# Two-layer trunk with attention, gated linear attention, convolution and feed-forward parts

A Trainium2 kernel in Tile, and a series of changes to it. Each change is traced through the code, then its result is given.

The kernel runs two layers whose `fm` and `tm` products are formed, for each chunk of the contraction, from three TensorE matmuls over hi and lo parts of the operands, with weights fetched by `wload` through the "raw", "whi" and "wlo" tiles. PSUM is divided by tag into four "mm", two "tr" and two "sd" banks, and the SBUF tiles made by `T` take slots from the counts in `BUFS`. Python generators for attention, for the linear-attention heads and for the end of the convolution stand in the list `bg`, and `step` advances the first two of them between weight groups, so their instructions are interleaved with the projections. Tile derives the semaphores from the accesses to each tile and gives a slot at a tile's first write, in code order within a tag. Branch results are summed through a DRAM buffer, with `mgold` reading back the sum of the earlier branches.

## The inputs

The reference program's inputs, by name, type and shape:

~~~text
x: float32 [1, 256, 1024]
c: float32 [1, 1024]
ctx: float32 [1, 256, 1024]
c_ctx: float32 [1024]
w_ada: float32 [2, 1024, 6144]
b_ada: float32 [2, 6144]
w_in: float32 [2, 1024, 9760]
q_norm: float32 [2, 128]
k_norm: float32 [2, 128]
w_att_o: float32 [2, 1024, 1024]
gla_w_a2: float32 [2, 2, 16, 512]
gla_b_a: float32 [2, 2, 512]
gla_norm: float32 [2, 256]
w_gla_o: float32 [2, 1024, 1024]
conv_w_dw: float32 [2, 31, 1, 1024]
conv_b_dw: float32 [2, 1024]
conv_ln_g: float32 [2, 1024]
conv_ln_b: float32 [2, 1024]
w_conv_o: float32 [2, 1024, 1024]
w_out: float32 [2, 1024, 1024]
ln1_g: float32 [2, 1024]
ln1_b: float32 [2, 1024]
w_ff_gate: float32 [2, 1024, 2816]
w_ff_up: float32 [2, 1024, 2816]
w_ff_down: float32 [2, 2816, 1024]
ln2_g: float32 [2, 1024]
ln2_b: float32 [2, 1024]
~~~

## The kernel

This version passes the check below. Parts that the changes do not touch are left out, as marked.

~~~python
import math
import numpy as np
import concourse.bacc as bacc
import concourse.bass as bass
import concourse.tile as tile
from concourse import mybir
from concourse.bass_utils import run_bass_kernel_spmd
from concourse.masks import make_identity
F32 = mybir.dt.float32
F32R = mybir.dt.float32r
U8 = mybir.dt.uint8
BF16 = mybir.dt.bfloat16
AF = mybir.ActivationFunctionType
ALU = mybir.AluOpType
AX = mybir.AxisListType
DEPTH = 2
D = 1024
KC = 8
NH = 8
HD = 128
GH = 4
CW = 31
DFF = 2816
FC = DFF // 128
ALPHA = (2.0 * DEPTH) ** 0.25
EPS = 1e-6
QSCALE = 128 ** -0.5
CONV_LAG = (2500, 2500)
NX_GLU, NX_FF = 2, 3
LEVELS = (1, 2, 4, 8, 16, 32, 64)
OFF = {1: 0, 2: 256, 4: 384, 8: 448, 16: 480, 32: 496, 64: 504, 128: 508}
NSUM = 510
FM_KG, FM_QG, FM_R, FM_GA, FM_GG, FM_GATE = 0, 4, 8, 16, 24, 32
C_TAP, C_CB, C_CG, C_CBETA, C_BA, C_GN, C_QN, C_KN, NCOL = 0, 248, 256, 264, 272, 280, 282, 283, 284
def cap(t, off, dims):
    a = t[:]
    return bass.AP(tensor=a.tensor, offset=a.offset + off, ap=[list(a.ap[0])] + [list(d) for d in dims])
def win(y, sel, off):
    return cap(y, sel.start * 271 + off, [[271, sel.stop - sel.start], [1, 256]])
class Trunk:
    BUFS = dict(hl=32, y=8, qt=8, kv=2, g=6, raw=3, whi=3, wlo=2, t4=4, tA=3, tB=5, pt=2, S=4, h1=4, sm=32, st=6,
                mc=3, half=1, cacc=1, jk=1)
    def __init__(self, nc, tc, I, O, pool, psum, cpool):
        self.nc, self.tc, self.I, self.O = nc, tc, I, O
        self.pool, self.psum, self.cpool = pool, psum, cpool
        self.n = 0
        self.fenced = self.lastmm = None
        self.bg = []
    def nm(self, s):
        self.n += 1
        return f"{s}_{self.n}"
    def T(self, tag, shape, dt=F32, name=None):
        return self.pool.tile(shape, dt, tag=tag, bufs=self.BUFS[tag], name=self.nm(name or tag))
    def PS(self, tag, shape=(128, 512)):
        return self.psum.tile(list(shape), F32, tag=tag, bufs=dict(mm=4, tr=2, sd=2)[tag], name=self.nm(tag))
    def step(self, n=1):
        for _ in range(n):
            for g in self.bg[:2]:
                try:
                    next(g)
                except StopIteration:
                    self.bg.remove(g)
    def rstd(self, out, in_, mul, add, n):
        nc = self.nc
        t = self.T("sm", [128, 4])
        if mul is None:
            nc.gpsimd.tensor_scalar(out=t[:, :n], in0=in_, scalar1=add, scalar2=None, op0=ALU.add)
        else:
            nc.gpsimd.tensor_scalar(out=t[:, :n], in0=in_, scalar1=mul, scalar2=add, op0=ALU.mult, op1=ALU.add)
        nc.gpsimd.tensor_tensor(out=out, in0=t[:, :n], in1=self.mhalf.to_broadcast([128, n]), op=ALU.pow)
    def split(self, hi, lo, src, eng=None):
        nc = self.nc
        nc.scalar.activation(out=hi, in_=src, func=AF.Copy)
        (eng or nc.vector).tensor_tensor(out=lo, in0=src, in1=hi.bitcast(F32), op=ALU.subtract)
    def wload(self, src, n=1024):
        nc, tc = self.nc, self.tc
        with tc.high_priority(offset=3000):
            raw = self.T("raw", [128, 1024])
            nc.sync.dma_start(out=raw[:, :n], in_=src)
            hi = self.T("whi", [128, 1024], F32R)
            lo = self.T("wlo", [128, 1024], F32R)
            self.split(hi[:, :n], lo[:, :n], raw[:, :n])
        return hi, lo
    def after(self, i, name):
        self.tc.add_manual_dep(i.ins, name, mybir.DependencyInfo(
            mybir.DependencyClass.NoSync, mybir.DependencyReason.DATA), reason="order")
    def mm(self, *a, **k):
        i = self.nc.tensor.matmul(*a, **k)
        if self.fenced is not None:
            self.after(i, self.fenced)
            self.fenced = None
        self.lastmm = i.ins.name
    def fence(self):
        self.fenced = self.lastmm
    def mm3(self, ps, w, xs, first, last):
        (wh, wl), (xh, xl) = w, xs
        mm = self.mm
        mm(ps, wh, xh, start=first, stop=False)
        mm(ps, wh, xl, start=False, stop=False)
        mm(ps, wl, xh, start=False, stop=last)
    def fm(self, src, ps, mov, m=128):
        hi, lo = self.wload(src, KC * m)
        for k in range(KC):
            s = slice(k * m, (k + 1) * m)
            self.mm3(ps, (hi[:, s], lo[:, s]), mov[k], k == 0, k == KC - 1)
    def tm(self, srcs, stat, tiles, ncol=512, pss=None):
        pss = [self.PS("mm") for _ in tiles]
        nk = 2 * len(srcs)
        for j, src in enumerate(srcs):
            hi, lo = self.wload(src, 2 * ncol)
            for i, t in enumerate(tiles):
                for kk in range(2):
                    k = 2 * j + kk
                    s = slice(kk * ncol, (kk + 1) * ncol)
                    xh, xl = stat(t, k)
                    mm = self.mm
                    o = pss[i][:, :ncol]
                    mm(o, xh, hi[:, s], start=(k == 0), stop=False)
                    mm(o, xh, lo[:, s], start=False, stop=False)
                    mm(o, xl, hi[:, s], start=False, stop=(k == nk - 1))
            self.step()
        return pss
    def consts(self):
        nc, I, cp = self.nc, self.I, self.cpool
        def C(name, shape, dt=F32):
            return cp.tile(shape, dt, name=name)
# ... lines 127 to 139 left out
    def load_consts(self):
        nc, I = self.nc, self.I
        mf = self.T("t4", [128, len(LEVELS), 128], name="mf")
        nc.sync.dma_start(out=mf, in_=I["masks"])
        nc.vector.tensor_copy(self.masks, mf)
    def layer_consts(self, l):
        nc, I = self.nc, self.I
        cols = self.cpool.tile([128, NCOL], F32, tag="cols", bufs=1, name=self.nm("cols"))
# ... lines 148 to 160 left out
    def silu_c(self):
        nc = self.nc
        c = self.T("tB", [128, KC, 32])
        nc.sync.dma_start(out=c, in_=self.I["cc"])
        t = self.T("tB", [128, KC, 32])
        nc.scalar.activation(out=t, in_=c, func=AF.Tanh, scale=0.5)
        nc.vector.tensor_scalar(out=t, in0=t, scalar1=0.5, scalar2=0.5, op0=ALU.mult, op1=ALU.add)
        nc.vector.tensor_tensor(out=self.sc, in0=t, in1=c, op=ALU.mult)
    def ada_gen(self, l, r, res):
# ... lines 170 to 207 left out
        yield
    def stats(self, st):
        nc = self.nc
        mv = self.T("sm", [128, 2])
        nc.vector.bn_aggr(out=mv, in_=st)
        rs = self.T("sm", [128, 1])
        self.rstd(rs, mv[:, 1:2], None, EPS, 1)
        return mv, rs
# ... lines 216 to 233 left out
    def k_proc(self, t, ps, rope):
        nc = self.nc
        ss = self.T("sm", [128, 2])
        for v in range(2):
            jk = self.T("jk", [128, 128], BF16)
            nc.scalar.activation(out=jk, in_=ps[:, v * 128:(v + 1) * 128], func=AF.Square,
                                 accum_out=ss[:, v:v + 1])
        rk = self.T("sm", [128, 2])
        self.rstd(rk, ss, 1.0 / HD, EPS, 2)
        nc.scalar.activation(out=self.v[:, t, :], in_=ps[:, 256:512], func=AF.Copy)
        kn = self.T("h1", [128, 2, 128], name="kn")
        nc.vector.tensor_tensor(out=kn, in0=ps[:, :256].rearrange("p (v d) -> p v d", v=2),
                                in1=rk.unsqueeze(2).to_broadcast([128, 2, 128]), op=ALU.mult)
        if rope:
            kr = self.T("h1", [128, 2, 128], name="kr")
            self.roped(kn, kr, self.rope[1][:, t], 2, nc.gpsimd)
            kn = kr
        tr = self.PS("tr", (128, 2, 128))
        for v in range(2):
            nc.tensor.transpose(tr[:, v, :], kn[:, v, :], self.ident)
        nc.scalar.activation(out=self.kT[:, :, t * 128:(t + 1) * 128], in_=tr, func=AF.Copy,
                             scale=1.0 if rope else self.col[:, C_KN:C_KN + 1])
    def roped(self, x, c, tab, n, eng):
        eng.tensor_tensor(out=c, in0=x, in1=tab[:, 0:1, :].to_broadcast([128, n, 128]), op=ALU.mult)
        eng.tensor_tensor(out=x, in0=x, in1=tab[:, 1:2, :].to_broadcast([128, n, 128]), op=ALU.mult)
        sw = x.rearrange("p n (i two) -> p n i two", two=2)
        cw = c.rearrange("p n (i two) -> p n i two", two=2)
        eng.tensor_tensor(out=cw, in0=cw, in1=sw[:, :, :, ::-1], op=ALU.add)
    def q_proc(self, t, n, ps, rope):
        nc = self.nc
        ss = self.T("sm", [128, 4])
        for h in range(4):
            jk = self.T("jk", [128, 128], BF16)
            nc.scalar.activation(out=jk, in_=ps[:, h * 128:(h + 1) * 128], func=AF.Square,
                                 accum_out=ss[:, h:h + 1])
        sc = self.cpool.tile([128, 4], F32, tag="qsc", bufs=16, name=self.nm("qsc"))
        self.rstd(sc, ss, None, HD * EPS, 4)
        pv = ps.rearrange("p (h d) -> p h d", h=4)
        qr = self.T("tB", [128, 4, 128], name="qr")
        if rope:
            self.roped(pv, qr, self.rope[0][:, t], 4, nc.vector)
        else:
            nc.scalar.activation(out=qr, in_=pv, func=AF.Copy)
        tr = self.PS("tr", (128, 4, 128))
        for h in range(4):
            nc.tensor.transpose(tr[:, h, :], qr[:, h, :], self.ident)
        qT = self.T("qt", [128, 4, 128], name="qT")
        nc.scalar.activation(out=qT, in_=tr, func=AF.Copy, scale=1.0 if rope else self.col[:, C_QN:C_QN + 1])
        self.qT[(t, n)] = (qT, sc)
    def attend(self, st, n, oa, ntok):
        nc = self.nc
        ko = 0 if st == 0 else 256
        nk = 512 - ko
        nkc = nk // 128
        for hh in range(4):
            h = 4 * n + hh
            for tt in range(2):
                t = 2 * st + tt
                qT, sc = self.qT[(t, n)]
                ps = self.PS("sd")
                nc.tensor.matmul(ps[:, :nk], qT[:, hh, :], self.kT[:, n, ko:512], start=True, stop=True)
                mx = self.T("sm", [128, 1])
                nc.vector.tensor_reduce(out=mx, in_=ps[:, :nk], op=ALU.max, axis=AX.X)
                nb = self.T("sm", [128, 1])
                nc.vector.scalar_tensor_tensor(out=nb, in0=mx, scalar=-1.0, in1=sc[:, hh:hh + 1],
                                               op0=ALU.mult, op1=ALU.mult)
                P = self.T("tA", [128, 512], name="P")
                sm = self.T("sm", [128, 1])
                nc.scalar.activation(out=P[:, :nk], in_=ps[:, :nk], func=AF.Exp, scale=sc[:, hh:hh + 1], bias=nb,
                                     accum_out=sm)
                ri = self.T("sm", [128, 1])
                nc.vector.reciprocal(out=ri, in_=sm)
                nc.vector.tensor_scalar(out=P[:, :nk], in0=P[:, :nk], scalar1=ri, scalar2=None, op0=ALU.mult)
                tr = self.PS("tr", (128, 4, 128))
                for c in range(nkc):
                    nc.tensor.transpose(tr[:, c, :], P[:, c * 128:(c + 1) * 128], self.ident)
                pt = self.T("pt", [128, 4, 128], name="pt")
                nc.scalar.activation(out=pt[:, :nkc], in_=tr[:, :nkc, :], func=AF.Copy)
                po = self.PS("sd", (128, 128))
                for c in range(nkc):
                    nc.tensor.matmul(po, self.v[:, ko // 128 + c, n * 128:(n + 1) * 128],
                                     pt[:, c, :], start=(c == 0), stop=(c == nkc - 1))
                cpg = 512 // ntok
                hi, lo = oa[h // cpg]
                a = (h % cpg) * 256 + t * 128
                self.split(hi[:, a:a + 128], lo[:, a:a + 128], po)
            yield
    def gla_prep(self, h):
        nc = self.nc
        ea = [self.T("tB", [128, 512], name="ea") for _ in range(2)]
        sums = [self.T("t4", [128, 2, NSUM], name="sums") for _ in range(2)]
        w2 = self.T("h1", [128, 2, 128], name="w2")
        nc.sync.dma_start(out=w2[:32], in_=self.I["w2"][self.l, h])
        for d in range(2):
            ps = self.PS("sd")
            nc.tensor.matmul(ps, w2[:32, d, :], self.glrT, start=True, stop=True)
            b = self.col[:, C_BA + d * 4 + h:C_BA + d * 4 + h + 1]
            nc.scalar.activation(out=ea[d], in_=ps, func=AF.Abs, bias=b)
            for s in range(2):
                nc.vector.tensor_scalar(out=sums[s][:, d, 0:256], in0=ps[:, s * 256:(s + 1) * 256], scalar1=b,
                                        scalar2=0.0, op0=ALU.add, op1=ALU.min)
        for d in range(2):
            nc.scalar.activation(out=ea[d], in_=ea[d], func=AF.Exp, scale=-1.0)
        for d in range(2):
            nc.scalar.activation(out=ea[d], in_=ea[d], func=AF.Ln, bias=1.0)
        for s in (1, 0):
            for d in range(2):
                g = sums[s][:, d, 0:256]
                nc.vector.tensor_tensor(out=g, in0=g, in1=ea[d][:, s * 256:(s + 1) * 256], op=ALU.subtract)
            for lev in LEVELS:
                a, n = OFF[lev], 256 // lev
                nc.vector.tensor_tensor(out=sums[s][:, :, a + n:a + n + n // 2], in0=sums[s][:, :, a:a + n:2],
                                        in1=sums[s][:, :, a + 1:a + n:2], op=ALU.add)
            nc.scalar.activation(out=sums[s], in_=sums[s], func=AF.Exp, scale=1.0 / 16)
        return sums
    def gla_head(self, h, kq, vg, og, last, me):
        nc = self.nc
        W = 256
        E = self.gla_prep(h)
        yield
        while self.bg[0] is not me[0]:
            yield
        X, at = {}, {}
        order = (1, 0)
        for s in order:
            X[s] = self.T("kv", [128, 4, W], name="X")
            nc.scalar.activation(out=cap(X[s], W, [[2 * W, 2], [1, W]]),
                                 in_=kq[s][:, 0:1, :].to_broadcast([128, 2, W]), func=AF.Copy)
            if last and s == 1:
                continue
            nc.vector.tensor_tensor(out=cap(X[s], 2 * W, [[-2 * W, 2], [1, W]]), in0=E[s][:, :, 0:W],
                                    in1=kq[s][:, 1:2, :].to_broadcast([128, 2, W]), op=ALU.mult)
            at[s] = self.T("h1", [128, 2, 128], name="at")
            ps = self.PS("sd", (128, 2, 128))
            for c in range(2):
                a = slice(c * 128, (c + 1) * 128)
                nc.tensor.matmul(ps[:, c, :], kq[s][:, 0, a], kq[s][:, 1, a], start=True, stop=True)
            nc.vector.tensor_tensor(out=at[s], in0=ps, in1=self.diag2.unsqueeze(1).to_broadcast([128, 2, 128]),
                                    op=ALU.mult)
        yield
        for i, lev in enumerate(LEVELS):
            nb = W // (2 * lev)
            for s in order:
                full = not (last and s == 1)
# ... lines 378 to 410 left out
        S = {}
        for s in order:
# ... lines 413 to 416 left out
            kt = self.T("tB", [128, 4, 128], name="kt")
            nc.scalar.activation(out=kt[:, :len(need)], in_=tr[:, :len(need)], func=AF.Copy)
            before = {}
            if s == 0:
                before[(0, 0)], before[(1, 1)] = S[0], S[1]
            for r in range(len(need) // 2):
                up = self.PS("sd", (128, 2, 256))
                for d in range(2):
                    i = r if d == 0 else len(need) // 2 + r
                    c = need[i][1]
                    nc.tensor.matmul(up[:, d, :], kt[:, i, :], vg[s][:, c, :], start=True, stop=True)
                    new = self.T("S", [128, 256], name="S")
                    old = before.get((d, c))
                    if old is None:
                        nc.scalar.activation(out=new, in_=up[:, d, :], func=AF.Copy)
                    else:
                        e = E[s][:, d, NSUM - 2 + c:NSUM - 1 + c]
                        nc.vector.scalar_tensor_tensor(out=new, in0=old, scalar=e, in1=up[:, d, :],
                                                       op0=ALU.mult, op1=ALU.add)
                    nx = c + 1 if d == 0 else c - 1
                    if 0 <= nx < 2:
                        before[(d, nx)] = new
                    else:
                        S[d] = new
            yield
            if last and s == 1:
                continue
            tr = self.PS("tr", (128, 2, 2, 128))
            for c in range(2):
                a = slice(c * 128, (c + 1) * 128)
                ps = self.PS("sd")
                ops = [(at[s][:, c, :], vg[s][:, c, :])]
                for d in range(2):
                    if before.get((d, c)) is not None:
                        ops.append((X[s][:, 2 - 2 * d, a], before[(d, c)]))
                for i, (l, r) in enumerate(ops):
                    nc.tensor.matmul(ps[:, :256], l, r, start=(i == 0), stop=(i == len(ops) - 1))
                on = self.T("h1", [128, 256], name="on")
                ss = self.T("sm", [128, 1])
                nc.scalar.activation(out=on, in_=ps[:, :256], func=AF.Square, accum_out=ss)
                rs = self.T("sm", [128, 1])
                self.rstd(rs, ss, 1.0 / 256, EPS, 1)
                nc.scalar.activation(out=on, in_=ps[:, :256], func=AF.Copy, scale=rs)
                for e in range(2):
                    nc.tensor.transpose(tr[:, e, c, :], on[:, e * 128:(e + 1) * 128], self.ident)
            for e in range(2):
                o = og[2 * h + e] if not last else og[h]
                a = slice(s * W, (s + 1) * W) if not last else slice(e * W, (e + 1) * W)
                nc.scalar.activation(out=o[:, a], in_=tr[:, e].rearrange("p c t -> p (c t)"), func=AF.Copy,
                                     scale=self.hcol[:, C_GN + e:C_GN + e + 1])
            yield
    def conv_gen(self, ys, grp, ntok, hl):
        nc = self.nc
        cpg = 512 // ntok
        y = ys[grp]
        for ci in range(cpg):
            k = grp * cpg + ci
            tap = lambda t: self.hcol[:, C_TAP + k * CW + t:C_TAP + k * CW + t + 1]
            cb = self.col[:, C_CB + k:C_CB + k + 1]
            sel = slice(0, 2) if cpg == 1 else slice(ci, ci + 1)
            n = 2 if cpg == 1 else 1
            acc = self.T("cacc", [128, n, 256], name="acc")
            nc.vector.tensor_scalar(out=acc, in0=win(y, sel, 0), scalar1=tap(0), scalar2=cb,
                                    op0=ALU.mult, op1=ALU.add)
            order = [t for t in range(1, CW) if t != 15] + [15]
            for i, t in enumerate(order):
                out = win(y, sel, 15) if t == 15 else acc
                nc.vector.scalar_tensor_tensor(out=out, in0=win(y, sel, t), scalar=tap(t), in1=acc,
                                               op0=ALU.mult, op1=ALU.add)
                if i % 8 == 7:
                    yield
            yv = win(y, sel, 15)
            if k == 0:
                nc.gpsimd.tensor_copy(self.csum_v(ntok), yv)
            else:
                nc.gpsimd.tensor_tensor(out=self.csum_v(ntok), in0=self.csum_v(ntok), in1=yv, op=ALU.add)
            yield
    def csum_v(self, ntok):
        return self.csum.rearrange("p (s t) -> p s t", t=256)[:, :ntok // 256, :]
    def conv_fin(self, ys, ntok, hl):
# ... lines 497 to 504 left out
        for g in range(ng):
            yv = win(ys[g], slice(0, 2), 15)
            mean = pm.rearrange("p (s t) -> p s t", t=256) if cpg == 1 else \
                pm[:, :256].unsqueeze(1).to_broadcast([128, 2, 256])
            nc.vector.tensor_tensor(out=yv, in0=yv, in1=mean, op=ALU.subtract)
            sq = self.T("tB", [128, 2, 256], name="sq")
            nc.scalar.activation(out=sq, in_=yv, func=AF.Square)
            av = acc.rearrange("p (s t) -> p s t", t=256)
            if g == 0:
                nc.gpsimd.tensor_copy(av, sq)
            else:
                nc.gpsimd.tensor_tensor(out=av, in0=av, in1=sq, op=ALU.add)
            yield
        if cpg == 2:
            nc.gpsimd.tensor_tensor(out=acc[:, :256], in0=acc[:, :256], in1=acc[:, 256:], op=ALU.add)
        for t in range(nt):
            nc.tensor.matmul(pv[:, t:t + 1], acc[:, t * 128:(t + 1) * 128], self.onecol, start=True, stop=True)
        var = self.T("sm", [128, 4])
        nc.vector.tensor_copy(var[:, :nt], pv[:, :nt])
        rs = self.T("sm", [128, 4])
        self.rstd(rs[:, :nt], var[:, :nt], None, EPS, nt)
        dg = self.T("tB", [128, 4, 128], name="dg")
        for t in range(nt):
            nc.vector.tensor_scalar(out=dg[:, t, :], in0=self.ident, scalar1=rs[:, t:t + 1], scalar2=float(D),
                                    op0=ALU.mult, op1=ALU.mult)
        pr = self.PS("sd")
        for t in range(nt):
            nc.tensor.matmul(pr[:, t * 128:(t + 1) * 128], self.onesD, dg[:, t, :], start=True, stop=True)
        yield
        for g in range(ng):
            yv = win(ys[g], slice(0, 2), 15)
            r = pr.rearrange("p (s t) -> p s t", t=256) if cpg == 1 else \
                pr[:, :256].unsqueeze(1).to_broadcast([128, 2, 256])
            nc.vector.tensor_tensor(out=yv, in0=yv, in1=r, op=ALU.mult)
            th = self.T("tA", [128, 2, 256], name="th")
            for out, func in ((th, AF.Tanh), (yv, AF.Identity)):
                for ci in range(cpg):
                    k = g * cpg + ci
                    sel = slice(0, 2) if cpg == 1 else slice(ci, ci + 1)
                    nc.scalar.activation(out=out[:, sel], in_=yv[:, sel], func=func,
                                         scale=self.hcol[:, C_CG + k:C_CG + k + 1],
                                         bias=self.hcol[:, C_CBETA + k:C_CBETA + k + 1])
            nc.vector.scalar_tensor_tensor(out=yv, in0=th, scalar=1.0, in1=yv, op0=ALU.add, op1=ALU.mult)
            hi = self.T("hl", [128, 512], F32R, name="cvh")
            lo = self.T("hl", [128, 512], F32R, name="cvl")
            self.split(hi.rearrange("p (s t) -> p s t", t=256), lo.rearrange("p (s t) -> p s t", t=256), yv)
            hl.append((hi, lo))
            yield
    def post_load(self, t, xsrc):
        u = [self.T("hl", [128, 512], name="u") for _ in range(2)]
        for n in range(2):
            self.nc.sync.dma_start(out=u[n], in_=xsrc[t][:, n * 512:(n + 1) * 512])
        return u, self.T("st", [128, 2, 6])
    def post_a(self, us, n, ps, fs, gate):
        nc = self.nc
        u, st = us
        t1 = self.T("tB", [128, 512], name="pt1")
        nc.vector.scalar_tensor_tensor(out=t1, in0=ps, scalar=fs, in1=gate[:, n * 512:(n + 1) * 512], op0=ALU.mult, op1=ALU.mult)
        nc.vector.scalar_tensor_tensor(out=u[n], in0=u[n], scalar=ALPHA, in1=t1, op0=ALU.mult, op1=ALU.add)
        nc.vector.bn_stats(out=st[:, n, :], in_=u[n])
    def post_b(self, t, us, ln, xdst, nxt):
        nc = self.nc
# ... lines 567 to 585 left out
        nxt[t] = xn
    def out_phase(self, srcs, stat, tiles, fs, l, lni, xsrc, xdst, nxt):
        nc, I = self.nc, self.I
        ln = []
# ... lines 590 to 632 left out
    def layer(self, l, xn, mod, x0, x1, x2, mgd):
# ... lines 634 to 642 left out
        def step(n=1):
            if ada:
                try:
                    next(ada[0])
                except StopIteration:
                    ada.pop(0)
            self.step(n)
        def movs(units):
            return [(units[k // cpg][0][:, (k % cpg) * ntok:(k % cpg + 1) * ntok],
                     units[k // cpg][1][:, (k % cpg) * ntok:(k % cpg + 1) * ntok])
                    for k in range(len(units) * cpg)]
        def group(src, g, mov, sl=None):
            ps = self.PS("mm")
            for ci in range(cpg):
                if sl is None:
                    self.fm(src(g * cpg + ci), ps[:, ci * ntok:(ci + 1) * ntok], mov)
                else:
                    self.fm(src(g * cpg + ci), ps[:, sl], [(a[:, sl], b[:, sl]) for a, b in mov])
                step()
            return ps
        def staged(first, total, prep, body, mid=None):
            if last:
                prep(0)
                for g in range(total):
                    if g == first and mid:
                        mid()
                    body(g, slice(0, 512), None)
                return
            for st in range(2):
                prep(st)
                for g in range(first):
                    sl = slice(st * 256, st * 256 + 256)
                    body(g, sl, sl)
            if mid:
                mid()
            for g in range(first, total):
                body(g, slice(0, 512), None)
        def pair(tag="hl"):
            return self.T(tag, [128, 512], F32R, name="hi"), self.T(tag, [128, 512], F32R, name="lo")
        wfm = lambda base: (lambda c: I["wfm"][l, base + c])
        h = [pair() for _ in range(KC)]
        mc = mod.pop((l, 0))
        def prep1(s):
            self.modulate([xn.pop(2 * s), xn.pop(2 * s + 1)], s, mc[:, s * 16:s * 16 + 8],
                          mc[:, s * 16 + 8:s * 16 + 16], lambda k: h[k], lambda k: s * 256)
        hx = [(a[:, :ntok], b[:, :ntok]) for a, b in h]
        stat = lambda t, k: (h[k][0][:, t * 128:(t + 1) * 128], h[k][1][:, t * 128:(t + 1) * 128])
        ys = []
        hl_cv = []
        self.csum = self.cpool.tile([128, 512], F32, tag="csum", bufs=1, name=self.nm("csum"))
        def glu(g, sl, only):
            pg = group(wfm(FM_GG), g, hx, only)
            ss = slice(sl.start // 256, sl.stop // 256)
            v = lambda t: t.rearrange("p (s t) -> p s t", t=256)[:, ss, :]
            th = self.T("tA", [128, 512], name="gth")
            nc.scalar.activation(out=th[:, sl], in_=pg[:, sl], func=AF.Tanh, scale=0.5)
            pa = group(wfm(FM_GA), g, hx, only)
            if len(ys) <= g:
                y = self.T("y", [128, 557], name="y")
                nc.gpsimd.memset(cap(y, 0, [[271, 3], [1, 15]]), 0.0)
                ys.append(y)
            nc.vector.scalar_tensor_tensor(out=win(ys[g], ss, 15), in0=v(th), scalar=1.0, in1=v(pa),
                                           op0=ALU.add, op1=ALU.mult)
            if sl.stop == 512:
                with tc.high_priority(offset=-CONV_LAG[l]):
                    for _ in self.conv_gen(ys, g, ntok, hl_cv):
                        pass
        attn = []
        def qkv():
            if last:
                prep1(1)
            self.kT = self.T("kv", [128, 2, 512], name="kT")
            self.v = self.T("kv", [128, 4, 256], name="v")
            pss = self.tm([I["wkv"][l, j] for j in range(4)], stat, [0, 1, 2, 3])
            for t in range(4):
                self.k_proc(t, pss[t], t < 2)
            for n in range(2):
                pss = self.tm([I["wq"][l, n, j] for j in range(4)], stat, tiles)
                for i, t in enumerate(tiles):
                    self.q_proc(t, n, pss[i], t < 2)
                for st in range(ntok // 256):
                    a = self.attend(st, n, oa, ntok)
                    self.bg.append(a)
                    attn.append(a)
        self.qT = {}
        oa = [pair() for _ in range(ng)]
        staged(NX_GLU, ng, prep1, glu, qkv)
        pg = self.PS("mm")
        self.fm(I["wglr"][l], pg[:32, :], h, m=32)
        self.glrT = self.cpool.tile([32, 512], F32, tag="glrT", bufs=1, name=self.nm("glrT"))
        nc.scalar.activation(out=self.glrT, in_=pg[:32, :], func=AF.Copy)
        og = [self.T("qt", [128, 512], name="og") for _ in range(ng)]
        heads = []
        def gla_in(hd):
            self.fence()
            kq = [self.T("g", [128, 2, 256], name="kq") for s in range(2)]
            vg = [self.T("g", [128, 2, 256], name="vg") for s in range(2)]
            ps = self.PS("mm")
            self.fm(I["wfm"][l, FM_KG + hd], ps, h)
            for s in range(2):
                nc.scalar.activation(out=kq[s][:, 0, :], in_=ps[:, s * 256:(s + 1) * 256], func=AF.Copy)
            step()
            ps = self.PS("mm")
            self.fm(I["wfm"][l, FM_QG + hd], ps[:, :ntok], hx)
            for s in range(ntok // 256):
                nc.scalar.activation(out=kq[s][:, 1, :], in_=ps[:, s * 256:(s + 1) * 256], func=AF.Copy, scale=QSCALE)
            step()
            pss = [self.PS("mm") for _ in range(4)]
            mm = self.mm
            for j in range(2):
                hi, lo = self.wload(I["wvg"][l, hd, j])
                for t in range(4):
                    o = pss[t][:, :256]
                    for kk in range(4):
                        k = 4 * j + kk
                        s = slice(kk * 256, (kk + 1) * 256)
                        xh, xl = stat(t, k)
                        mm(o, xh, hi[:, s], start=(k == 0), stop=False)
                        mm(o, xh, lo[:, s], start=False, stop=False)
                        mm(o, xl, hi[:, s], start=False, stop=(k == KC - 1))
                step()
            for t in range(4):
                nc.scalar.activation(out=vg[t // 2][:, t % 2, :], in_=pss[t][:, :256], func=AF.Copy)
            me = []
            g = self.gla_head(hd, kq, vg, og, last, me)
            me.append(g)
            self.bg.append(g)
            heads.append(g)
        gla_in(0)
        def branch(i, src, wy, gates, mid=None):
            mov = movs(src)
            out = []
            for g in range(ng):
                if mid and g == ng // 2:
                    mid()
                if gates is None:
                    pg = group(wfm(FM_GATE + 8 * (0, 2, 1)[i]), g, hx)
                    th = self.T("tA", [128, 512], name="tg")
                    nc.scalar.activation(out=th, in_=pg, func=AF.Tanh, scale=0.5)
                else:
                    th = gates[g]
                if i:
                    old = self.T("pt", [128, 512], name="mgold")
                    nc.sync.dma_start(out=old, in_=mgd[i - 1][g])
                py = group(lambda c: I["wbr"][l, wy, c], g, mov)
                p = self.T("tB", [128, 512], name="mgp")
                nc.vector.scalar_tensor_tensor(out=p, in0=th, scalar=1.0, in1=py, op0=ALU.add, op1=ALU.mult)
                if i:
                    nc.gpsimd.tensor_tensor(out=p, in0=p, in1=old, op=ALU.add)
                if i < 2:
                    nc.sync.dma_start(out=mgd[i][g], in_=p)
                else:
                    hi, lo = pair()
                    self.split(hi, lo, p)
                    out.append((hi, lo))
            return out
        def finish(gens):
            while any(g in self.bg for g in gens):
                self.step()
# ... lines 802 to 805 left out
        self.bg.append(fin)
        def mid():
            finish(heads[:1])
            gla_in(2)
# ... lines 810 to 835 left out
        mg = branch(2, ogs, 1, sg)
        def tok(units):
            def f(t, k):
                o = (k % cpg) * ntok + t * 128
                return units[k // cpg][0][:, o:o + 128], units[k // cpg][1][:, o:o + 128]
            return f
# ... lines 842 to 846 left out
        def prep2(s):
            self.modulate([xm.pop(2 * s), xm.pop(2 * s + 1)], s, mc[:, s * 16 + 8:s * 16 + 16],
                          mc2[:, s * 16:s * 16 + 8], lambda k: h2[k // cpg],
                          lambda k: (k % cpg) * ntok + s * 256)
# ... lines 851 to 853 left out
        act = []
        def ffn(g, sl, only):
            pg = group(lambda c: I["wff"][l, 0, c], g, mov, only)
            th = self.T("tA", [128, 512], name="fth")
# ... lines 858 to 884 left out
def rope_tables():
    t = np.arange(256)
    row = (t // 64).astype(np.float32)
    col = (t % 64).astype(np.float32)
    inv = (np.float32(10000.0) ** (-np.arange(0, 64, 2, dtype=np.float32) / np.float32(64))).astype(np.float32)
    ang = np.concatenate([row[:, None] * inv, col[:, None] * inv], axis=-1).astype(np.float32)
    c, s = np.cos(ang).astype(np.float32), np.sin(ang).astype(np.float32)
    ce = np.repeat(c, 2, axis=1)
    se = np.stack([s, -s], axis=-1).reshape(256, 128)
    cs = np.stack([ce, se], axis=1).reshape(2, 128, 2, 128)
    return np.ascontiguousarray(cs.transpose(1, 0, 2, 3))
def level_masks():
    j = np.arange(128)[:, None]
    i = np.arange(128)[None, :]
    m = [((j // (2 * s) == i // (2 * s)) & (j // s != i // s)) for s in LEVELS]
    return np.ascontiguousarray(np.stack(m, axis=1).astype(np.float32))
def pack(x, c, ctx, c_ctx, w_ada, b_ada, w_in, q_norm, k_norm, w_att_o, gla_w_a2, gla_b_a, gla_norm, w_gla_o,
         conv_w_dw, conv_b_dw, conv_ln_g, conv_ln_b, w_conv_o, w_out, ln1_g, ln1_b, w_ff_gate, w_ff_up, w_ff_down,
         ln2_g, ln2_b):
    L = DEPTH
    f = lambda a: np.ascontiguousarray(a)
    def fmaj(w, m=128):
        l, k, n = w.shape
        return f(w.reshape(l, k // 128, 128, n // m, m).transpose(0, 3, 2, 1, 4).reshape(l, n // m, 128, k // 128 * m))
    def tmaj(w, n=512):
        l, k, nn = w.shape
        kk = 1024 // n
        return f(w.reshape(l, k // (128 * kk), kk, 128, nn // n, n).transpose(0, 4, 1, 3, 2, 5)
                 .reshape(l, nn // n, k // (128 * kk), 128, 1024))
# ... lines 914 to 938 left out
def kernel(**inputs):
    arrays = pack(**{k: np.asarray(v) for k, v in inputs.items()})
    nc = bacc.Bacc("TRN2", target_bir_lowering=False, num_devices=1)
    I = {k: nc.dram_tensor("in_" + k, a.shape, mybir.dt.from_np(a.dtype), kind="ExternalInput").ap()
         for k, a in arrays.items()}
    O = {"out": nc.dram_tensor("out_x", (2, 128, D), F32, kind="ExternalOutput").ap()}
    with tile.TileContext(nc) as tc:
        with tc.tile_pool(name="cp", bufs=1) as cpool, tc.tile_pool(name="sb", bufs=1) as pool, \
                tc.tile_pool(name="ps", bufs=1, space=bass.MemoryType.PSUM) as psum:
            Trunk(nc, tc, I, O, pool, psum, cpool).run()
    r = run_bass_kernel_spmd(nc, [{"in_" + k: a for k, a in arrays.items()}], core_ids=[0])
    return r.results[0]["out_x"].reshape(1, 256, D)
~~~

## The check

Each version is built for the chip and then run in the instruction-level simulator with its race detector on. The run must end, and the outputs must be finite and agree with the reference within bounds. A version can fail by a data race (a PSUM bank conflict among them), a semaphore race, a deadlock, NaN or inf, wrong values, a read of memory that it has not written, or a refusal by the build. The simulator fills memory that was never written with NaN and refuses most reads of bytes that still belong to an earlier tile. Tile gives a tile its slot at its first write; tiles of one tag take their slots in the order in which the code first writes them, while other ready work may be reordered; a deadlock over slots is found when the kernel is built.

## Change 1, to the kernel above

~~~diff
--- before.py
+++ after.py
@@ -38,7 +38,7 @@
 def win(y, sel, off):
     return cap(y, sel.start * 271 + off, [[271, sel.stop - sel.start], [1, 256]])
 class Trunk:
-    BUFS = dict(hl=32, y=8, qt=8, kv=2, g=6, raw=3, whi=3, wlo=2, t4=4, tA=3, tB=5, pt=2, S=4, h1=4, sm=32, st=6,
+    BUFS = dict(hl=32, y=8, qt=8, kv=2, g=6, raw=3, whi=3, wlo=2, t4=4, tA=3, tB=5, pt=2, S=4, h1=4, sm=16, sa=8, sg=6, st=6,
                 mc=3, half=1, cacc=1, jk=1)
     def __init__(self, nc, tc, I, O, pool, psum, cpool):
         self.nc, self.tc, self.I, self.O = nc, tc, I, O
@@ -60,9 +60,9 @@
                     next(g)
                 except StopIteration:
                     self.bg.remove(g)
-    def rstd(self, out, in_, mul, add, n):
-        nc = self.nc
-        t = self.T("sm", [128, 4])
+    def rstd(self, out, in_, mul, add, n, tag="sm"):
+        nc = self.nc
+        t = self.T(tag, [128, 4])
         if mul is None:
             nc.gpsimd.tensor_scalar(out=t[:, :n], in0=in_, scalar1=add, scalar2=None, op0=ALU.add)
         else:
@@ -248,7 +248,7 @@
             kr = self.T("h1", [128, 2, 128], name="kr")
             self.roped(kn, kr, self.rope[1][:, t], 2, nc.gpsimd)
             kn = kr
-        tr = self.PS("tr", (128, 2, 128))
+        tr = self.PS("mm", (128, 2, 128))
         for v in range(2):
             nc.tensor.transpose(tr[:, v, :], kn[:, v, :], self.ident)
         nc.scalar.activation(out=self.kT[:, :, t * 128:(t + 1) * 128], in_=tr, func=AF.Copy,
@@ -274,7 +274,7 @@
             self.roped(pv, qr, self.rope[0][:, t], 4, nc.vector)
         else:
             nc.scalar.activation(out=qr, in_=pv, func=AF.Copy)
-        tr = self.PS("tr", (128, 4, 128))
+        tr = self.PS("mm", (128, 4, 128))
         for h in range(4):
             nc.tensor.transpose(tr[:, h, :], qr[:, h, :], self.ident)
         qT = self.T("qt", [128, 4, 128], name="qT")
@@ -452,10 +452,10 @@
                 for i, (l, r) in enumerate(ops):
                     nc.tensor.matmul(ps[:, :256], l, r, start=(i == 0), stop=(i == len(ops) - 1))
                 on = self.T("h1", [128, 256], name="on")
-                ss = self.T("sm", [128, 1])
+                ss = self.T("sg", [128, 1])
                 nc.scalar.activation(out=on, in_=ps[:, :256], func=AF.Square, accum_out=ss)
-                rs = self.T("sm", [128, 1])
-                self.rstd(rs, ss, 1.0 / 256, EPS, 1)
+                rs = self.T("sg", [128, 1])
+                self.rstd(rs, ss, 1.0 / 256, EPS, 1, "sg")
                 nc.scalar.activation(out=on, in_=ps[:, :256], func=AF.Copy, scale=rs)
                 for e in range(2):
                     nc.tensor.transpose(tr[:, e, c, :], on[:, e * 128:(e + 1) * 128], self.ident)
@@ -519,10 +519,10 @@
             nc.gpsimd.tensor_tensor(out=acc[:, :256], in0=acc[:, :256], in1=acc[:, 256:], op=ALU.add)
         for t in range(nt):
             nc.tensor.matmul(pv[:, t:t + 1], acc[:, t * 128:(t + 1) * 128], self.onecol, start=True, stop=True)
-        var = self.T("sm", [128, 4])
+        var = self.T("sg", [128, 4])
         nc.vector.tensor_copy(var[:, :nt], pv[:, :nt])
-        rs = self.T("sm", [128, 4])
-        self.rstd(rs[:, :nt], var[:, :nt], None, EPS, nt)
+        rs = self.T("sg", [128, 4])
+        self.rstd(rs[:, :nt], var[:, :nt], None, EPS, nt, "sg")
         dg = self.T("tB", [128, 4, 128], name="dg")
         for t in range(nt):
             nc.vector.tensor_scalar(out=dg[:, t, :], in0=self.ident, scalar1=rs[:, t:t + 1], scalar2=float(D),
@@ -536,7 +536,7 @@
             r = pr.rearrange("p (s t) -> p s t", t=256) if cpg == 1 else \
                 pr[:, :256].unsqueeze(1).to_broadcast([128, 2, 256])
             nc.vector.tensor_tensor(out=yv, in0=yv, in1=r, op=ALU.mult)
-            th = self.T("tA", [128, 2, 256], name="th")
+            th = self.T("pt", [128, 2, 256], name="th")
             for out, func in ((th, AF.Tanh), (yv, AF.Identity)):
                 for ci in range(cpg):
                     k = g * cpg + ci
@@ -694,15 +694,14 @@
             pg = group(wfm(FM_GG), g, hx, only)
             ss = slice(sl.start // 256, sl.stop // 256)
             v = lambda t: t.rearrange("p (s t) -> p s t", t=256)[:, ss, :]
-            th = self.T("tA", [128, 512], name="gth")
-            nc.scalar.activation(out=th[:, sl], in_=pg[:, sl], func=AF.Tanh, scale=0.5)
-            pa = group(wfm(FM_GA), g, hx, only)
             if len(ys) <= g:
                 y = self.T("y", [128, 557], name="y")
                 nc.gpsimd.memset(cap(y, 0, [[271, 3], [1, 15]]), 0.0)
                 ys.append(y)
-            nc.vector.scalar_tensor_tensor(out=win(ys[g], ss, 15), in0=v(th), scalar=1.0, in1=v(pa),
-                                           op0=ALU.add, op1=ALU.mult)
+            yv = win(ys[g], ss, 15)
+            nc.scalar.activation(out=yv, in_=v(pg), func=AF.Tanh, scale=0.5)
+            pa = group(wfm(FM_GA), g, hx, only)
+            nc.vector.scalar_tensor_tensor(out=yv, in0=yv, scalar=1.0, in1=v(pa), op0=ALU.add, op1=ALU.mult)
             if sl.stop == 512:
                 with tc.high_priority(offset=-CONV_LAG[l]):
                     for _ in self.conv_gen(ys, g, ntok, hl_cv):
~~~

The change divides the "sm" tag into "sm", "sa" and "sg", moves the k_proc and q_proc transposes to "mm" and conv_fin's th to "pt", and writes glu's tanh into y. Two things are to be checked: whether each transpose tile gets an "mm" slot while tm's pss tiles await their readers, and whether "pt" and "sg" have enough slots for everything live in them.

`tm` can fill all four "mm" slots with `pss`. In `k_proc` the readers of `ps` are two Squares, the Copy into `self.v` and the product into `kn`; in `q_proc` they are four Squares and then `roped` or a Copy into `qr`. All stand before the transposes and none reads `tr`. So `pss[t]` can give up its slot before the transpose tile of the same t needs one. One Copy into `self.kT` or `qT` then empties that tile, and eight "qt" slots take the eight `qT` of the first layer.

In "pt", `th` is released by the `scalar_tensor_tensor` after the activations and attend's `pt` by the matmuls into `po`. In code order only one `mgold` is unread at a time, because its add stands before the next load, so the second slot keeps turning over.

"sg" serves only the lines of the diff. A head's chunk has `ss`, `t` and `rs`, and `conv_fin` has `var`, `t` and `rs`. No `yield` stands between the first write of an "sg" tile and its last read, so in code order three at most are live, in six slots. The tanh in `ys[g]` is read by the product before `conv_gen` is entered.

Verdict: it passes the check.

Result: the version passed the check.

## Change 2, to the kernel above

This one passes the check and is taken as given; a later change starts from it.

~~~diff
--- before.py
+++ after.py
@@ -81,13 +81,11 @@
             lo = self.T("wlo", [128, 1024], F32R)
             self.split(hi[:, :n], lo[:, :n], raw[:, :n])
         return hi, lo
-    def after(self, i, name):
-        self.tc.add_manual_dep(i.ins, name, mybir.DependencyInfo(
-            mybir.DependencyClass.NoSync, mybir.DependencyReason.DATA), reason="order")
     def mm(self, *a, **k):
         i = self.nc.tensor.matmul(*a, **k)
         if self.fenced is not None:
-            self.after(i, self.fenced)
+            self.tc.add_manual_dep(i.ins, self.fenced, mybir.DependencyInfo(
+                mybir.DependencyClass.NoSync, mybir.DependencyReason.DATA), reason="order")
             self.fenced = None
         self.lastmm = i.ins.name
     def fence(self):
@@ -320,7 +318,7 @@
             yield
     def gla_prep(self, h):
         nc = self.nc
-        ea = [self.T("tB", [128, 512], name="ea") for _ in range(2)]
+        ea = self.T("t4", [128, 2, 512], name="ea")
         sums = [self.T("t4", [128, 2, NSUM], name="sums") for _ in range(2)]
         w2 = self.T("h1", [128, 2, 128], name="w2")
         nc.sync.dma_start(out=w2[:32], in_=self.I["w2"][self.l, h])
@@ -328,35 +326,30 @@
             ps = self.PS("sd")
             nc.tensor.matmul(ps, w2[:32, d, :], self.glrT, start=True, stop=True)
             b = self.col[:, C_BA + d * 4 + h:C_BA + d * 4 + h + 1]
-            nc.scalar.activation(out=ea[d], in_=ps, func=AF.Abs, bias=b)
+            nc.scalar.activation(out=ea[:, d, :], in_=ps, func=AF.Abs, bias=b)
             for s in range(2):
                 nc.vector.tensor_scalar(out=sums[s][:, d, 0:256], in0=ps[:, s * 256:(s + 1) * 256], scalar1=b,
                                         scalar2=0.0, op0=ALU.add, op1=ALU.min)
-        for d in range(2):
-            nc.scalar.activation(out=ea[d], in_=ea[d], func=AF.Exp, scale=-1.0)
-        for d in range(2):
-            nc.scalar.activation(out=ea[d], in_=ea[d], func=AF.Ln, bias=1.0)
+        nc.scalar.activation(out=ea, in_=ea, func=AF.Exp, scale=-1.0)
+        nc.scalar.activation(out=ea, in_=ea, func=AF.Ln, bias=1.0)
         for s in (1, 0):
-            for d in range(2):
-                g = sums[s][:, d, 0:256]
-                nc.vector.tensor_tensor(out=g, in0=g, in1=ea[d][:, s * 256:(s + 1) * 256], op=ALU.subtract)
+            g = sums[s][:, :, 0:256]
+            nc.vector.tensor_tensor(out=g, in0=g, in1=ea[:, :, s * 256:(s + 1) * 256], op=ALU.subtract)
             for lev in LEVELS:
                 a, n = OFF[lev], 256 // lev
                 nc.vector.tensor_tensor(out=sums[s][:, :, a + n:a + n + n // 2], in0=sums[s][:, :, a:a + n:2],
                                         in1=sums[s][:, :, a + 1:a + n:2], op=ALU.add)
             nc.scalar.activation(out=sums[s], in_=sums[s], func=AF.Exp, scale=1.0 / 16)
         return sums
-    def gla_head(self, h, kq, vg, og, last, me):
+    def gla_head(self, h, kq, vg, og, last):
         nc = self.nc
         W = 256
         E = self.gla_prep(h)
         yield
-        while self.bg[0] is not me[0]:
-            yield
         X, at = {}, {}
         order = (1, 0)
         for s in order:
-            X[s] = self.T("kv", [128, 4, W], name="X")
+            X[s] = self.T("t4", [128, 4, W], name="X")
             nc.scalar.activation(out=cap(X[s], W, [[2 * W, 2], [1, W]]),
                                  in_=kq[s][:, 0:1, :].to_broadcast([128, 2, W]), func=AF.Copy)
             if last and s == 1:
@@ -660,12 +653,10 @@
                     self.fm(src(g * cpg + ci), ps[:, sl], [(a[:, sl], b[:, sl]) for a, b in mov])
                 step()
             return ps
-        def staged(first, total, prep, body, mid=None):
+        def staged(first, total, prep, body):
             if last:
                 prep(0)
                 for g in range(total):
-                    if g == first and mid:
-                        mid()
                     body(g, slice(0, 512), None)
                 return
             for st in range(2):
@@ -673,8 +664,6 @@
                 for g in range(first):
                     sl = slice(st * 256, st * 256 + 256)
                     body(g, sl, sl)
-            if mid:
-                mid()
             for g in range(first, total):
                 body(g, slice(0, 512), None)
         def pair(tag="hl"):
@@ -707,26 +696,14 @@
                 with tc.high_priority(offset=-CONV_LAG[l]):
                     for _ in self.conv_gen(ys, g, ntok, hl_cv):
                         pass
-        attn = []
-        def qkv():
-            if last:
-                prep1(1)
-            self.kT = self.T("kv", [128, 2, 512], name="kT")
-            self.v = self.T("kv", [128, 4, 256], name="v")
-            pss = self.tm([I["wkv"][l, j] for j in range(4)], stat, [0, 1, 2, 3])
-            for t in range(4):
-                self.k_proc(t, pss[t], t < 2)
-            for n in range(2):
-                pss = self.tm([I["wq"][l, n, j] for j in range(4)], stat, tiles)
-                for i, t in enumerate(tiles):
-                    self.q_proc(t, n, pss[i], t < 2)
-                for st in range(ntok // 256):
-                    a = self.attend(st, n, oa, ntok)
-                    self.bg.append(a)
-                    attn.append(a)
-        self.qT = {}
-        oa = [pair() for _ in range(ng)]
-        staged(NX_GLU, ng, prep1, glu, qkv)
+        staged(NX_GLU, ng, prep1, glu)
+        if last:
+            prep1(1)
+        self.kT = self.T("kv", [128, 2, 512], name="kT")
+        self.v = self.T("kv", [128, 4, 256], name="v")
+        pss = self.tm([I["wkv"][l, j] for j in range(4)], stat, [0, 1, 2, 3])
+        for t in range(4):
+            self.k_proc(t, pss[t], t < 2)
         pg = self.PS("mm")
         self.fm(I["wglr"][l], pg[:32, :], h, m=32)
         self.glrT = self.cpool.tile([32, 512], F32, tag="glrT", bufs=1, name=self.nm("glrT"))
@@ -763,12 +740,21 @@
                 step()
             for t in range(4):
                 nc.scalar.activation(out=vg[t // 2][:, t % 2, :], in_=pss[t][:, :256], func=AF.Copy)
-            me = []
-            g = self.gla_head(hd, kq, vg, og, last, me)
-            me.append(g)
+            g = self.gla_head(hd, kq, vg, og, last)
             self.bg.append(g)
             heads.append(g)
+        attn = []
         gla_in(0)
+        self.qT = {}
+        oa = [pair() for _ in range(ng)]
+        for n in range(2):
+            pss = self.tm([I["wq"][l, n, j] for j in range(4)], stat, tiles)
+            for i, t in enumerate(tiles):
+                self.q_proc(t, n, pss[i], t < 2)
+            for st in range(ntok // 256):
+                a = self.attend(st, n, oa, ntok)
+                self.bg.append(a)
+                attn.append(a)
         def branch(i, src, wy, gates, mid=None):
             mov = movs(src)
             out = []
~~~

## Change 3, on top of change 1

~~~diff
--- before.py
+++ after.py
@@ -285,39 +285,49 @@
         ko = 0 if st == 0 else 256
         nk = 512 - ko
         nkc = nk // 128
-        for hh in range(4):
+        P = {}
+        def scores(hh, tt):
+            qT, sc = self.qT[(2 * st + tt, n)]
+            ps = self.PS("sd")
+            nc.tensor.matmul(ps[:, :nk], qT[:, hh, :], self.kT[:, n, ko:512], start=True, stop=True)
+            mx = self.T("sa", [128, 1])
+            nc.vector.tensor_reduce(out=mx, in_=ps[:, :nk], op=ALU.max, axis=AX.X)
+            nb = self.T("sa", [128, 1])
+            nc.vector.scalar_tensor_tensor(out=nb, in0=mx, scalar=-1.0, in1=sc[:, hh:hh + 1],
+                                           op0=ALU.mult, op1=ALU.mult)
+            p = self.T("tA", [128, 512], name="P")
+            sm = self.T("sa", [128, 1])
+            nc.scalar.activation(out=p[:, :nk], in_=ps[:, :nk], func=AF.Exp, scale=sc[:, hh:hh + 1], bias=nb,
+                                 accum_out=sm)
+            ri = self.T("sa", [128, 1])
+            nc.vector.reciprocal(out=ri, in_=sm)
+            nc.vector.tensor_scalar(out=p[:, :nk], in0=p[:, :nk], scalar1=ri, scalar2=None, op0=ALU.mult)
+            P[(hh, tt)] = p
+        def values(hh, tt):
             h = 4 * n + hh
-            for tt in range(2):
-                t = 2 * st + tt
-                qT, sc = self.qT[(t, n)]
-                ps = self.PS("sd")
-                nc.tensor.matmul(ps[:, :nk], qT[:, hh, :], self.kT[:, n, ko:512], start=True, stop=True)
-                mx = self.T("sm", [128, 1])
-                nc.vector.tensor_reduce(out=mx, in_=ps[:, :nk], op=ALU.max, axis=AX.X)
-                nb = self.T("sm", [128, 1])
-                nc.vector.scalar_tensor_tensor(out=nb, in0=mx, scalar=-1.0, in1=sc[:, hh:hh + 1],
-                                               op0=ALU.mult, op1=ALU.mult)
-                P = self.T("tA", [128, 512], name="P")
-                sm = self.T("sm", [128, 1])
-                nc.scalar.activation(out=P[:, :nk], in_=ps[:, :nk], func=AF.Exp, scale=sc[:, hh:hh + 1], bias=nb,
-                                     accum_out=sm)
-                ri = self.T("sm", [128, 1])
-                nc.vector.reciprocal(out=ri, in_=sm)
-                nc.vector.tensor_scalar(out=P[:, :nk], in0=P[:, :nk], scalar1=ri, scalar2=None, op0=ALU.mult)
-                tr = self.PS("tr", (128, 4, 128))
-                for c in range(nkc):
-                    nc.tensor.transpose(tr[:, c, :], P[:, c * 128:(c + 1) * 128], self.ident)
-                pt = self.T("pt", [128, 4, 128], name="pt")
-                nc.scalar.activation(out=pt[:, :nkc], in_=tr[:, :nkc, :], func=AF.Copy)
-                po = self.PS("sd", (128, 128))
-                for c in range(nkc):
-                    nc.tensor.matmul(po, self.v[:, ko // 128 + c, n * 128:(n + 1) * 128],
-                                     pt[:, c, :], start=(c == 0), stop=(c == nkc - 1))
-                cpg = 512 // ntok
-                hi, lo = oa[h // cpg]
-                a = (h % cpg) * 256 + t * 128
-                self.split(hi[:, a:a + 128], lo[:, a:a + 128], po)
-            yield
+            t = 2 * st + tt
+            p = P.pop((hh, tt))
+            tr = self.PS("tr", (128, 4, 128))
+            for c in range(nkc):
+                nc.tensor.transpose(tr[:, c, :], p[:, c * 128:(c + 1) * 128], self.ident)
+            pt = self.T("pt", [128, 4, 128], name="pt")
+            nc.scalar.activation(out=pt[:, :nkc], in_=tr[:, :nkc, :], func=AF.Copy)
+            po = self.PS("sd", (128, 128))
+            for c in range(nkc):
+                nc.tensor.matmul(po, self.v[:, ko // 128 + c, n * 128:(n + 1) * 128],
+                                 pt[:, c, :], start=(c == 0), stop=(c == nkc - 1))
+            cpg = 512 // ntok
+            hi, lo = oa[h // cpg]
+            a = (h % cpg) * 256 + t * 128
+            self.split(hi[:, a:a + 128], lo[:, a:a + 128], po)
+        units = [(hh, tt) for hh in range(4) for tt in range(2)]
+        for i, u in enumerate(units + [None]):
+            if u:
+                scores(*u)
+            if i:
+                values(*units[i - 1])
+            if i % 2 == 0 and i:
+                yield
     def gla_prep(self, h):
         nc = self.nc
         ea = [self.T("tB", [128, 512], name="ea") for _ in range(2)]
~~~

The change splits attend into scores and values, issues scores one unit ahead of values, and takes the small statistics from "sa". Two things are to be checked: whether "tA" can supply every P that stays live across a yield alongside its other users, and whether the two "sd" slots always let a pending po proceed when the next unit's ps is written first.

The loop yields at i = 2, 4, 6 and 8. At the first three, one `P` is live, because `scores` has run one unit ahead; at 8 none is. A resumed generator holds at most two `P`, and its neighbour in `bg[:2]` one; the transposes that free the older of the two do not wait for the newer. In the first layer the first two generators get four advances from the second query `tm` and end at the next step. The other two need five, so six of the twelve steps of the remaining GLU groups finish all four. `glu` writes its tanh into `ys`, so no other printed line there takes "tA". In the last layer each `n` adds one generator, and five of the eight steps of the remaining GLU groups finish both.

In "sd" the order is ps0, ps1, po0, ps2, po1. Both readers of each `ps`, the maximum and the Exp, stand in the same `scores` call, and both readers of `po` in the same `values` call. A pending `po` therefore waits only for readers coded before it.

Those need "sa" tiles, four per unit in eight slots and all read inside `scores`, and a "tA" slot for `P`. Neither depends on the pending `po`.

Verdict: it passes the check.

Result: the version passed the check.

## Change 4, on top of change 2

~~~diff
--- before.py
+++ after.py
@@ -530,17 +530,18 @@
                 pr[:, :256].unsqueeze(1).to_broadcast([128, 2, 256])
             nc.vector.tensor_tensor(out=yv, in0=yv, in1=r, op=ALU.mult)
             th = self.T("tA", [128, 2, 256], name="th")
-            for out, func in ((th, AF.Tanh), (yv, AF.Identity)):
+            u = self.T("tB", [128, 2, 256], name="u")
+            for out, func in ((th, AF.Tanh), (u, AF.Identity)):
                 for ci in range(cpg):
                     k = g * cpg + ci
                     sel = slice(0, 2) if cpg == 1 else slice(ci, ci + 1)
                     nc.scalar.activation(out=out[:, sel], in_=yv[:, sel], func=func,
                                          scale=self.hcol[:, C_CG + k:C_CG + k + 1],
                                          bias=self.hcol[:, C_CBETA + k:C_CBETA + k + 1])
-            nc.vector.scalar_tensor_tensor(out=yv, in0=th, scalar=1.0, in1=yv, op0=ALU.add, op1=ALU.mult)
+            nc.vector.scalar_tensor_tensor(out=u, in0=th, scalar=1.0, in1=u, op0=ALU.add, op1=ALU.mult)
             hi = self.T("hl", [128, 512], F32R, name="cvh")
             lo = self.T("hl", [128, 512], F32R, name="cvl")
-            self.split(hi.rearrange("p (s t) -> p s t", t=256), lo.rearrange("p (s t) -> p s t", t=256), yv)
+            self.split(hi, lo, u.rearrange("p s t -> p (s t)"))
             hl.append((hi, lo))
             yield
     def post_load(self, t, xsrc):
~~~

The change makes conv_fin write the Identity activation and the gated product to a new "tB" tile u, then split u flattened into hi and lo. Two things are to be checked: whether the flattened u gives hi and lo the same element order that movs expects, and whether "tB" can give u a slot beside the other tiles of that tag.

`u` has shape [128, 2, 256], and flattening it puts element (s, t) at s * 256 + t. `movs` cuts `hi` at multiples of `ntok`, which with `ntok` of 256 is the boundary between s = 0 and s = 1. The order of elements is right.

"hl" has 32 slots. In the first layer `h` holds eight pairs and `oa` eight pairs, which is all 32. Every gate group reads all of `hx`, and every `py` group of a branch reads all of its `mov`, so these tiles stay until the last groups. The first `cvh` therefore has no slot, and `u` stays in "tB", waiting for `split` to read it. `step` inside `group` keeps resuming `fin`, and each further iteration of its last loop writes another `u`, for which "hl" is not needed. Five of them fill the five "tB" slots.

The branch then asks "tB" for `mgp` and gets none, so its `py` stays unread in "mm". The four "mm" slots fill and no later group runs. Those groups hold the last reads of `oa` and `h`, which alone would give `cvh` a slot. The circle is closed and the build stops.

Verdict: it deadlocks.

Result: the version deadlocked.

~~~text
DeadlockException: Deadlock detected!
Tile cols_2119_10175 (needed by I-10176, InstDMACopy from kernel.py::146) is waiting for a slot of tag 'cols' of pool 'cp' (bufs=1); all of that tag's slots are held by cols_49_240.
Tile mgold_1206_5369 (needed by I-5370, InstDMACopy from kernel.py::773) is waiting for a slot of tag 'pt' of pool 'sb' (bufs=2); all of that tag's slots are held by mgold_1148_5089, mgold_1175_5219.
[cut]
~~~
